# A change to a kernel

A Trainium2 kernel in Tile. Each change is traced through the code before it is run; then its result is given, and at the end why.

## The inputs

From the reference program:

~~~python
D_MODEL = 1024
BATCH = 1
SEQ = 512
DEPTH = 1
MEM_LEN = 256
CONV_CH = 512
CONV_GROUPS = 8
CONV_WIDTH = 3
MOBA_HEADS = 8
MOBA_HEAD_DIM = 64
MOBA_WIDTH = MOBA_HEADS * MOBA_HEAD_DIM
MOBA_BLOCK = 256
MOBA_TOPK = 3
MOBA_QCHUNK = 16
MEM_HEADS = 4
MEM_HEAD_DIM = 128
MEM_WIDTH = MEM_HEADS * MEM_HEAD_DIM
N_BRANCH = 3
IN_SPLITS = [CONV_CH, CONV_CH, CONV_CH, MOBA_WIDTH, MOBA_WIDTH, MOBA_WIDTH, MEM_WIDTH,
             D_MODEL, D_MODEL, D_MODEL]
IN_COLS = sum(IN_SPLITS)
D_FF = 2816
FFN_CONV_WIDTH = 3
EPS = 1e-6
kernel_name = "hybrid_gated_conv_moba_memxattn_block"
_drawn_inputs = setup_inputs
def setup_inputs(seed: int = 0) -> dict:
    key = jax.random.key(seed)
    ks = jax.random.split(key, 24)
    nrm = lambda k, shape, scale: jax.random.normal(k, shape, jnp.float32) * scale
    D = D_MODEL
    return {
        "x": nrm(ks[0], (BATCH, SEQ, D), 1.0),
        "mem": nrm(ks[1], (BATCH, MEM_LEN, D), 1.0),
        "g_mix": 1.0 + nrm(ks[2], (D,), 0.02),
        "w_in": nrm(ks[3], (D, IN_COLS), D ** -0.5),
        "b_gate": nrm(ks[4], (N_BRANCH * D,), 0.02),
        "conv_w": nrm(ks[5], (CONV_WIDTH, CONV_CH), CONV_WIDTH ** -0.5),
        "conv_b": nrm(ks[6], (CONV_CH,), 0.02),
        "moba_q_gain": 1.0 + nrm(ks[7], (MOBA_HEAD_DIM,), 0.02),
        "moba_k_gain": 1.0 + nrm(ks[8], (MOBA_HEAD_DIM,), 0.02),
        "g_mem": 1.0 + nrm(ks[9], (D,), 0.02),
        "w_mem_kv": nrm(ks[10], (D, 2 * MEM_WIDTH), D ** -0.5),
        "memq_gain": 1.0 + nrm(ks[11], (MEM_HEAD_DIM,), 0.02),
        "memk_gain": 1.0 + nrm(ks[12], (MEM_HEAD_DIM,), 0.02),
        "w_br_conv": nrm(ks[13], (CONV_CH, D), CONV_CH ** -0.5),
        "w_br_moba": nrm(ks[14], (MOBA_WIDTH, D), MOBA_WIDTH ** -0.5),
        "w_br_mem": nrm(ks[15], (MEM_WIDTH, D), MEM_WIDTH ** -0.5),
        "w_o": nrm(ks[16], (D, D), D ** -0.5),
        "g_ffn": 1.0 + nrm(ks[17], (D,), 0.02),
        "w_up": nrm(ks[18], (D, 2 * D_FF), D ** -0.5),
        "ffn_conv_w": nrm(ks[19], (FFN_CONV_WIDTH, D_FF), FFN_CONV_WIDTH ** -0.5),
        "ffn_conv_b": nrm(ks[20], (D_FF,), 0.02),
        "w_down": nrm(ks[21], (D_FF, D), D_FF ** -0.5),
    }
def setup_inputs(seed=0):
    import zlib
    import numpy as np
    out = dict(_drawn_inputs(seed))
    spreads = {}
    factors = {'g_mix': 2.931,
     'b_gate': 8.0,
     'conv_b': 21.052,
     'moba_q_gain': 25.127,
     'moba_k_gain': 30.624,
     'g_mem': 8.0,
     'memq_gain': 8.0,
     'memk_gain': 8.0,
     'g_ffn': 14.063,
     'ffn_conv_b': 19.57}
    for name, (base, spread) in spreads.items():
        noise = np.random.default_rng([zlib.crc32(name.encode()), seed]).standard_normal(out[name].shape)
        drawn = base * np.exp(spread * noise) if base else spread * noise
        out[name] = __import__('jax').numpy.asarray(drawn.astype(out[name].dtype))
    for name, factor in factors.items():
        out[name] = (out[name] * factor).astype(out[name].dtype)
    return out
~~~

## The kernel

This version passes the check below.

~~~python
from contextlib import ExitStack
import concourse.bass as bass
import concourse.bass_isa as bass_isa
import concourse.tile as tile
from concourse import mybir
from concourse._compat import with_exitstack
F32 = mybir.dt.float32
FR = mybir.dt.float32r
AF = mybir.ActivationFunctionType
ALU = mybir.AluOpType
RED = bass_isa.ReduceOp
AX = mybir.AxisListType
P = 128
S = 512
D = 1024
KD = D // P
ML = 256
NF = 22
EPS = 1e-6
NEG = -3.0e38
LOOK = 2
AHEAD = 5
NWARM = 16
FAST = frozenset(range(6, 21))
LEAD = 7
SPILL = (14, 15, 16, 17)
PLAN = """
x0 c0 c1 x1 c2 x2 q0 q1 x0 c0 c1 Q0 x1 c2 Q1 c3 x3 x4 q2 c4 x2 q1 c3 Q2 q3 x5 x6 c5 q4 x7 x3 Q3
x4 q2 c4 Q4 q3 x5 Q5 q5 q6 q7 x6 c5 Q6 q4 x7 q5 q6 q7 m0 m1 m2 m3 c6 m4 m5 m6 m7 R0 R0 m0 R0 R0
m1 R0 c7 m2 m3 c6 R0 R0 R0 R0 R0 m4 m5 m6 m7 c7 n0 n1 n2 n3 Q7 Q7 c8 c8 n4 n5 n6 n7 s0 s1 K0 K1
c9 c9 s2 s3 N0 c10 h0 N0 c10 N0 h0 N0 h0 N0 K2 c11 h1 c11 N0 h1 h1 K3 c12 h2 c12 N0 h2 N0 h2 N0
K0 K1 V0 V1 c13 h3 c13 h3 h3 V2 V3 K2 K3 c14 h4 c14 h4 h4 V4 V5 c15 h5 c15 h5 h5 V6 V7 N0 c16 h6
c16 h6 h6 C0 h7 h7 h7
"""
VEC = {}
_c = 0
for _n, _w in (
    ("g_mix", 8), ("g_mem", 8), ("g_ffn", 8), ("b_gate", 24),
    ("conv_w", 12), ("conv_b", 4),
    ("q_gain", 1), ("k_gain", 1), ("mq_gain", 1), ("mk_gain", 1),
    ("f_w", 66), ("f_b", 22),
):
    VEC[_n] = (_c, _w)
    _c += _w
NVEC = _c
T_B, T_C, T_X, T_Q, T_K, T_V, T_QM, T_G = 0, 4, 8, 12, 16, 20, 24, 28
def weight_units():
    u = []
    def inner(m, c, nk):
        u.extend((m, k, c) for k in range(nk))
    def outer(m, cs, nk):
        u.extend((m, k, c) for k in range(nk) for c in cs)
    outer("w_in", range(T_QM, T_QM + 4), KD)
    for c in range(4):
        inner("w_mem_kv", c, KD)
    outer("w_mem_kv", range(4, 8), KD)
    for c in range(4):
        for t in (T_C, T_X, T_B):
            inner("w_in", t + c, KD)
    for p in range(4):
        if p == 3:
            outer("w_in", range(T_V, T_V + 4), KD)
        inner("w_in", T_Q + p, KD)
        inner("w_in", T_K + p, KD)
    for g, m, ahead in ((0, "w_br_conv", 0), (2, "w_br_mem", 0), (1, "w_br_moba", AHEAD)):
        n = max(ahead, 1)
        for j in range(n):
            inner("w_in", T_G + 8 * g + j, KD)
        for j in range(8):
            inner(m, j, 4)
            if n + j < 8:
                inner("w_in", T_G + 8 * g + n + j, KD)
    outer("w_o", range(4), KD)
    for c in range(4, 8):
        inner("w_o", c, KD)
    outer("w_up", (0, NF, 1, NF + 1), KD)
    for f in range(2, NF):
        if f in FAST:
            for ks in (range(4), range(4, KD)):
                for c in (f, NF + f):
                    u.extend(("w_up", k, c) for k in ks)
        else:
            inner("w_up", f, KD)
            inner("w_up", NF + f, KD)
    outer("w_down", range(4), NF)
    for c in range(4, 8):
        inner("w_down", c, NF)
    return u
def piece_sizes(n):
    s = [2, 2, 4]
    while sum(s) < n:
        s.append(min(8, n - sum(s)))
    return s
@with_exitstack
def layer_kernel(ctx: ExitStack, tc: tile.TileContext, xT, memT, vecs, ws, outT):
    nc = tc.nc
    units = weight_units()
    sizes = piece_sizes(len(units))
    cp = ctx.enter_context(tc.tile_pool(name="cp", bufs=1))
    wp = ctx.enter_context(tc.tile_pool(name="wp", bufs=3))
    tp = ctx.enter_context(tc.tile_pool(name="tp", bufs=8))
    ps = ctx.enter_context(tc.tile_pool(name="ps", bufs=1, space=bass.MemoryType.PSUM))
    hp = ctx.enter_context(tc.tile_pool(name="hp", bufs=16))
    mp = ctx.enter_context(tc.tile_pool(name="mp", bufs=8))
    ctx.enter_context(tc.manual_schedule(engines={mybir.EngineType.PE}))
    mid = ctx.enter_context(ExitStack())
    cm = mid.enter_context(tc.tile_pool(name="cm", bufs=1))
    count = [0]
    def nm(s):
        count[0] += 1
        return f"{s}_{count[0]}"
    tmps = [0]
    def tmp(n=S, dt=F32):
        i = tmps[0]
        if i is not None:
            tmps[0] = (i + 1) % 10
            if i >= 8:
                return cm.tile([P, n], dt, tag="tmp", name=nm("tmp"), bufs=2)
        return tp.tile([P, n], dt, tag="tmp", name=nm("tmp"), bufs=8)
    PSB = {"acc": 4, "s": 2, "m": 2}
    def bank(tag="acc"):
        return ps.tile([P, 512], F32, tag=tag, name=nm(tag), bufs=PSB[tag])
    warm = cm.tile([P, ML], FR, name="warm")
    nc.vector.memset(warm.bitcast(F32), 0.0)
    vec = cp.tile([P, NVEC], F32, name="vec")
    nc.scalar.dma_start(vec, vecs)
    def V(name, i=0):
        c = VEC[name][0] + i
        return vec[:, c : c + 1]
    nc.scalar.preload_act_table_set("natural_log_exp_and_others")
    eps = cp.tile([P, 1], F32, name="eps")
    nc.vector.memset(eps, EPS)
    half_b = cp.tile([P, 24], F32, name="half_b")
    tasks = []
    clock = [0]
    def spawn(gen, delay=0):
        tasks.append([clock[0] + delay, gen])
    def advance():
        clock[0] += 1
        for t in list(tasks):
            if t[0] <= clock[0]:
                try:
                    t[0] = clock[0] + next(t[1])
                except StopIteration:
                    tasks.remove(t)
    st = {"u": 0, "left": 0, "off": 0, "loaded": 0, "dram": 0, "cut": 0, "use": 0, "n": 0, "look": 0}
    raws, cuts = {}, {}
    def load_piece():
        i = st["loaded"]
        if i >= len(sizes):
            return
        n = sizes[i]
        raw = wp.tile([P, 8 * P], F32, tag="raw", name=nm("raw"), bufs=3)
        d0 = st["dram"]
        nc.sync.dma_start(
            raw[:, : n * P], ws[d0 : d0 + n * P * P].rearrange("(p c) -> p c", p=P)
        )
        st["dram"] = d0 + n * P * P
        raws[i] = raw
        st["loaded"] = i + 1
    def cut_steps():
        i = st["cut"]
        if i >= len(sizes):
            return
        while st["loaded"] <= i:
            load_piece()
        m = sizes[i] * P
        raw = raws.pop(i)
        hi = wp.tile([P, 8 * P], FR, tag="hi", name=nm("hi"), bufs=3)
        lo = wp.tile([P, 8 * P], FR, tag="lo", name=nm("lo"), bufs=3)
        nc.scalar.activation(hi[:, :m], raw[:, :m], AF.Copy)
        st["cut"] = i + 1
        yield
        nc.vector.tensor_sub(lo[:, :m], raw[:, :m], hi[:, :m].bitcast(F32))
        cuts[i] = (hi, lo)
    def cut_piece():
        for _ in cut_steps():
            pass
    def take(want, n=1):
        for i in range(n):
            assert units[st["u"] + i] == want[i], (units[st["u"] + i], want[i])
        if st["left"] == 0:
            i = st["use"]
            st["use"] = i + 1
            while st["cut"] <= min(i + st["look"], len(sizes) - 1):
                cut_piece()
            while st["loaded"] < min(st["cut"] + 2, len(sizes)):
                load_piece()
            cuts.pop(i - 1, None)
            st["left"], st["off"] = sizes[i], 0
        assert st["left"] >= n
        hi, lo = cuts[st["use"] - 1]
        o = st["off"] * P
        st["off"] += n
        st["left"] -= n
        st["u"] += n
        return hi[:, o : o + n * P], lo[:, o : o + n * P]
    def passed(n):
        st["n"] += n
        while st["n"] >= 4:
            st["n"] -= 4
            advance()
    def mm3(out, l, r, start, stop):
        nc.tensor.matmul(out, l[0], r[0], start=start, stop=False)
        nc.tensor.matmul(out, l[1], r[0], start=False, stop=False)
        nc.tensor.matmul(out, l[0], r[1], start=False, stop=stop)
    def split_steps(dst, src, scale=None):
        hi, lo = dst
        if scale is None:
            nc.scalar.activation(hi, src, AF.Copy)
            yield
            nc.vector.tensor_sub(lo, src, hi.bitcast(F32))
        else:
            nc.scalar.activation(hi, src, AF.Copy, scale=scale)
            yield
            nc.vector.scalar_tensor_tensor(
                lo, src, scale, hi.bitcast(F32), op0=ALU.mult, op1=ALU.subtract
            )
    def split(dst, src, scale=None):
        for _ in split_steps(dst, src, scale):
            pass
    def proj_inner(mat, col, rhs, tag="acc"):
        out = bank(tag)
        nk = len(rhs)
        for k in range(nk):
            mm3(out, take([(mat, k, col)]), rhs[k], k == 0, k == nk - 1)
            if k < nk - 1:
                passed(1)
        return out
    def proj_outer(mat, cols, rhs, tags):
        outs = [bank(t) for t in tags]
        nk = len(rhs)
        for k in range(nk):
            for o, c in zip(outs, cols):
                mm3(o, take([(mat, k, c)]), rhs[k], k == 0, k == nk - 1)
            if k < nk - 1:
                passed(len(cols))
        return outs
    def small(n):
        return tp.tile([P, n], F32, tag=f"ty{n}", name=nm("ty"), bufs=6)
    def fold(dst, src, op):
        nc.vector.tensor_reduce(
            dst, src.rearrange("p (b i) -> p b i", i=32), axis=AX.X, op=op, apply_transpose=True
        )
    def spread(dst, src):
        n = src.shape[-1]
        nc.vector.transpose(
            dst.rearrange("p (b i) -> p b i", i=32),
            src.unsqueeze(2).to_broadcast([src.shape[0], n, 32]),
        )
    def join_steps(part, op, width=P, act=True):
        def shift(n):
            swap = small(part.shape[-1])
            for a in range(0, P, n):
                dst, src = swap[a : a + n, :], part[a ^ n : (a ^ n) + n, :]
                if act:
                    nc.scalar.activation(dst, src, AF.Copy)
                else:
                    nc.vector.tensor_copy(dst, src)
            return swap
        if width == P:
            swap = shift(64)
            yield
            nc.vector.tensor_tensor(part, part, swap, op=op)
            yield
        swap = shift(32)
        yield
        nc.vector.tensor_tensor(part, part, swap, op=op)
    def join(part, op, width=P):
        for _ in join_steps(part, op, width):
            pass
    def root_steps(w, v):
        s = small(v.shape[-1])
        nc.scalar.activation(s, v, AF.Ln, bias=eps)
        nc.scalar.activation(s, s, AF.Exp, scale=-0.5)
        yield
        nc.vector.scalar_tensor_tensor(w, v, EPS, s, op0=ALU.add, op1=ALU.mult)
        yield
        nc.vector.scalar_tensor_tensor(w, w, -0.5, s, op0=ALU.mult, op1=ALU.mult)
        yield
        nc.vector.scalar_tensor_tensor(w, w, 1.5, s, op0=ALU.add, op1=ALU.mult)
    def inv_root(v):
        w = small(v.shape[-1])
        for _ in root_steps(w, v):
            pass
        return w
    def row_steps(out, w, mean):
        part = small(mean.shape[-1] // 32)
        fold(part, mean, ALU.add)
        yield
        yield from join_steps(part, ALU.add, act=False)
        yield
        yield from root_steps(w, part)
        yield
        spread(out, w)
    def head_norm(q, gain, wait):
        n = q.shape[-1]
        sq = tmp()[:, :n]
        nc.scalar.activation(sq, q, AF.Square, scale=P ** -0.5)
        part = small(n // 32)
        fold(part, sq, ALU.add)
        join(part, ALU.add)
        r = inv_root(part)
        yield wait
        rows = tmp()[:, :n]
        spread(rows, r)
        nc.vector.scalar_tensor_tensor(q, q, gain, rows, op0=ALU.mult, op1=ALU.mult)
    yp = mid.enter_context(tc.tile_pool(name="yp", bufs=8))
    att = mid.enter_context(ExitStack())
    vp = att.enter_context(tc.tile_pool(name="vp", bufs=8))
    sp = att.enter_context(tc.tile_pool(name="sp", bufs=2))
    start = ExitStack()
    start.enter_context(
        tc.manual_schedule(
            engines={
                mybir.EngineType.DVE, mybir.EngineType.Activation, mybir.EngineType.SP
            }
        )
    )
    xr, mraw, xs = [], [], []
    def load_x(k):
        xr.append(mp.tile([P, S], F32, tag="mj", name=nm("xr")))
        nc.sync.dma_start(xr[k], xT[:, k, :])
    def load_mem(k):
        mr = vp.tile([P, 2, ML], F32, tag="v", name=nm("mr"))
        nc.sync.dma_start(mr, memT[:, k : k + 2, :])
        mraw.extend([mr[:, 0, :], mr[:, 1, :]])
    for step in "xwwxwxxwxxwxxmwmmm":
        if step == "x":
            load_x(len(xr))
        elif step == "w":
            load_piece()
        else:
            load_mem(len(mraw))
    ss_x = vp.tile([P, S], F32, tag="v", name="ss_x")
    rb = cm.tile([P, S], F32, name="rb")
    spots = [("st", 9)] * 8 + [("ph", 4)] * 3 + [("pl", 4)] * 3 + [("S", 2)] * 2
    spots = iter(spots)
    def spot():
        tag, n = next(spots)
        return sp.tile([P, 1280 if tag == "S" else S], FR, tag=tag, name=nm("xs"), bufs=n)[:, :S]
    junk = bank("s")
    for _ in range(NWARM):
        nc.tensor.matmul(junk[:, :ML], warm[:, :P], warm, start=True, stop=True)
    ss_m = sp.tile([P, ML], F32, tag="mb", name="ss_m", bufs=2)
    rmb = sp.tile([P, ML], F32, tag="mb", name="rmb", bufs=2)
    rmw = cp.tile([P, 8], F32, name="rmw")
    rmcol = cp.tile([P, 2], F32, name="rmcol")
    qacc = [bank("acc") for _ in range(4)]
    mh, hx, qm_n, kk, km, vm = ([] for _ in range(6))
    def x_split(k):
        xs.append((spot(), spot()))
        yield from split_steps(xs[k], xr[k], V("g_mix", k))
    def m_split(k):
        t = yp.tile([P, 2 * ML], FR, tag="yb", name=nm("mh"), bufs=8)
        mh.append((t[:, :ML], t[:, ML:]))
        yield from split_steps(mh[k], mraw[k], V("g_mem", k))
    def x_square(k):
        t = tmp() if k else ss_x
        nc.scalar.activation(t, xr[k], AF.Square, scale=D ** -0.5)
        yield
        if k:
            nc.vector.tensor_add(ss_x, ss_x, t)
    def m_square(k):
        t = tmp()[:, :ML] if k else ss_m
        nc.scalar.activation(t, mraw[k], AF.Square, scale=D ** -0.5)
        if k:
            nc.gpsimd.tensor_add(ss_m, ss_m, t)
        yield
    def q_scale(i):
        q = yp.tile([P, S], F32, tag="yr", name=nm("qmn"), bufs=7)
        nc.vector.tensor_mul(q, qacc[i], rb)
        qm_n.append(q)
        yield
    def h_steps(k):
        hl = tuple(hp.tile([P, S], FR, tag="h", name=nm("h")) for _ in range(2))
        nc.vector.scalar_tensor_tensor(
            xr[k], xr[k], V("g_mix", k), rb, op0=ALU.mult, op1=ALU.mult
        )
        yield
        hx.append(hl)
        yield from split_steps(hl, xr[k])
    def qm(k):
        for c in range(4):
            if k == KD - 1 and c == 2:
                yield
            mm3(qacc[c], take([("w_in", k, T_QM + c)]), xs[k], k == 0, k == KD - 1)
        yield
    def mem_k(c):
        acc = bank("s" if c < 2 else "acc")
        for k in range(KD):
            mm3(acc[:, :ML], take([("w_mem_kv", k, c)]), mh[k], k == 0, k == KD - 1)
        kk.append(tmp()[:, :ML])
        yield
        nc.scalar.activation(kk[c], acc[:, :ML], AF.Copy)
    vacc = []
    def mem_v(k):
        if k == 0:
            vacc.extend(bank("acc") for _ in range(2))
        w = take([("w_mem_kv", k, 4 + c) for c in range(4)], 4)
        for t in range(2):
            l = tuple(a[:, t * P : (t + 1) * P] for a in mh[k])
            mm3(vacc[t], l, w, k == 0, k == KD - 1)
        yield
    first = []
    def conv_c(i):
        first.append(proj_inner("w_in", T_C, xs))
        yield
    begin = {
        "x": x_split, "m": m_split, "q": x_square, "n": m_square, "h": h_steps,
        "c": lambda i: cut_steps(), "Q": qm, "K": mem_k, "V": mem_v, "C": conv_c, "s": q_scale,
        "R": lambda i: row_steps(rb, small(16), ss_x), "N": lambda i: row_steps(rmb, rmw, ss_m),
    }
    steps = {}
    for step in PLAN.split():
        if step not in steps:
            steps[step] = begin[step[0]](int(step[1:]))
        next(steps[step], None)
    st["look"] = LOOK
    start.close()
    nc.vector.tensor_scalar_mul(
        half_b, vec[:, VEC["b_gate"][0] : VEC["b_gate"][0] + 24], 0.5
    )
    def mem_values():
        for a in range(4):
            r = slice(32 * a, 32 * a + 32)
            nc.scalar.activation(rmcol[r, :], rmw[r, a:8:4], AF.Copy)
        for t in range(2):
            hl = tuple(vp.tile([P, S], FR, tag="v", name=nm("vm")) for _ in range(2))
            split(hl, vacc[t], rmcol[:, t : t + 1])
            vm.append(hl)
        yield 1
    spawn(mem_values(), 1)
    def mem_key(i):
        t = vp.tile([P, 2 * ML], FR, tag="v", name=nm("km"))
        hl = (t[:, :ML], t[:, ML : 2 * ML])
        km.append(hl)
        nc.vector.tensor_mul(kk[i], kk[i], rmb)
        yield from head_norm(kk[i], V("mk_gain"), 2)
        split(hl, kk[i])
    for i in range(4):
        spawn(mem_key(i), 2 + 4 * i)
    y_mem = []
    def mem_head(i):
        qh = (
            sp.tile([P, S], FR, tag="st", name=nm("qmh"), bufs=9),
            sp.tile([P, S], FR, tag="st", name=nm("qml"), bufs=9),
        )
        yield from head_norm(qm_n[i], V("mq_gain"), 4)
        split(qh, qm_n[i])
        yield 4
        sb = sp.tile([P, 1280], F32, tag="S", name=nm("S"), bufs=2)
        for t in range(2):
            acc = bank("s")
            l = tuple(a[:, t * P : (t + 1) * P] for a in km[i])
            mm3(acc, l, qh, True, True)
            nc.scalar.activation(sb[:, t * S : (t + 1) * S], acc, AF.Copy)
        mx = tmp()
        nc.vector.tensor_max(mx, sb[:, :S], sb[:, S : 2 * S])
        mb = sp.tile([P, S], F32, tag="mb", name=nm("mb"), bufs=2)
        nc.gpsimd.partition_all_reduce(mb, mx, P, RED.max)
        pr = []
        for t in range(2):
            a = sb[:, t * S : (t + 1) * S]
            nc.vector.tensor_sub(a, a, mb)
            nc.scalar.activation(a, a, AF.Exp, scale=128.0 ** -0.5)
            hl = tuple(
                sp.tile([P, S], FR, tag=g, name=nm(g), bufs=4) for g in ("ph", "pl")
            )
            split(hl, a)
            pr.append(hl)
        nc.vector.tensor_add(mx, sb[:, :S], sb[:, S : 2 * S])
        part = small(16)
        fold(part, mx, ALU.add)
        join(part, ALU.add)
        nc.vector.reciprocal(part, part)
        yield 6
        acc = bank("m")
        for t in range(2):
            l = tuple(a[:, i * P : (i + 1) * P] for a in vm[t])
            mm3(acc, l, pr[t], t == 0, t == 1)
        y = yp.tile([P, S], F32, tag="yr", name=nm("ymem"), bufs=7)
        s = tmp()
        spread(s, part)
        nc.vector.tensor_mul(y, acc, s)
        y_mem.append(y)
    for i in range(4):
        spawn(mem_head(i), 1 + 7 * i)
    def conv3(u, w, b):
        t = tmp()
        nc.scalar.activation(t, u[:, 0:S], AF.Identity, bias=b, scale=w[0])
        nc.vector.scalar_tensor_tensor(t, u[:, 1 : S + 1], w[1], t, op0=ALU.mult, op1=ALU.add)
        nc.vector.scalar_tensor_tensor(t, u[:, 2 : S + 2], w[2], t, op0=ALU.mult, op1=ALU.add)
        return t
    y_conv = []
    for c in range(4):
        src = xs if c == 0 else hx
        cc = tmp()
        if c == 0:
            nc.vector.tensor_mul(cc, first[0], rb)
            nc.vector.tensor_mul(cc, cc, rb)
        else:
            nc.scalar.activation(cc, proj_inner("w_in", T_C + c, src), AF.Copy)
        passed(1)
        acc = proj_inner("w_in", T_X + c, src)
        u = tp.tile([P, S + 2], F32, tag="u", name=nm("u"), bufs=2)
        nc.gpsimd.memset(u[:, 0:2], 0.0)
        nc.vector.tensor_mul(u[:, 2 : S + 2], acc, cc)
        t = conv3(u, [V("conv_w", 4 * i + c) for i in range(3)], V("conv_b", c))
        passed(1)
        acc = proj_inner("w_in", T_B + c, src)
        if c == 0:
            nc.vector.tensor_mul(t, t, rb)
        nc.vector.tensor_mul(t, acc, t)
        hl = tuple(yp.tile([P, S], FR, tag="yb", name=nm("yc"), bufs=8) for _ in range(2))
        split(hl, t)
        y_conv.append(hl)
        passed(1)
    qkn = [[None, None] for _ in range(4)]
    def halves(j):
        return slice(64 * j, 64 * j + 64), slice(64 - 64 * j, 128 - 64 * j)
    def pair(p):
        part = small(32)
        for i, first in enumerate((T_Q, T_K)):
            t = mp.tile([P, S], F32, tag="mj", name=nm("qkn"))
            qkn[p][i] = t
            acc = proj_inner("w_in", first + p, hx)
            nc.scalar.activation(t, acc, AF.Copy)
            sq = tmp()
            nc.scalar.activation(sq, acc, AF.Square, scale=64.0 ** -0.5)
            fold(part[:, 16 * i : 16 * i + 16], sq, ALU.add)
            passed(1)
        join(part, ALU.add, 64)
        r = inv_root(part)
        for i, gain in enumerate(("q_gain", "k_gain")):
            rows = tmp()
            spread(rows, r[:, 16 * i : 16 * i + 16])
            t = qkn[p][i]
            nc.vector.scalar_tensor_tensor(t, t, V(gain), rows, op0=ALU.mult, op1=ALU.mult)
    vt = []
    def values():
        accs = [bank("acc") for _ in range(4)]
        for k in range(KD):
            w = take([("w_in", k, T_V + c) for c in range(4)], 4)
            for t in range(4):
                l = tuple(a[:, t * P : (t + 1) * P] for a in hx[k])
                mm3(accs[t], l, w, k == 0, k == KD - 1)
            if k < KD - 1:
                passed(4)
        for t in range(4):
            tiles = []
            for i in range(2):
                w = vp.tile([P, S], FR, tag="v", name=nm("v"))
                vw = w.rearrange("p (q b c) -> p q b c", q=2, b=4)
                src = accs[t][:, 256 * i : 256 * i + 256]
                src = src.rearrange("p (q j c) -> p q j c", q=2, j=2)
                with tc.high_priority():
                    split((vw[:, :, 0:4:3, :], vw[:, :, 1:3, :]), src)
                tiles.append(w)
            vt.append(tiles)
        passed(4)
    OFF = (0, 512, 896, 1152)
    pairs, qs = {}, {}
    def moba_head(h):
        p, j = divmod(h, 2)
        own, oth = halves(j)
        kn = qkn[p][1][own, :]
        if j == 0:
            qs[p] = tuple(
                sp.tile([P, S], FR, tag="st", name=nm(n), bufs=9)
                for n in ("qh", "ql", "qh", "ql")
            )
            split(qs[p][:2], qkn[p][0])
            for a, b in zip(qs[p][:2], qs[p][2:]):
                for dst, src in (
                    (b[own, :], a[oth, :]), (b[oth, :], a[oth, :]), (a[oth, :], a[own, :])
                ):
                    nc.sync.dma_start(dst.bitcast(F32), src.bitcast(F32))
        q_hi, q_lo = qs[p][2 * j : 2 * j + 2]
        k2 = sp.tile([P, S], FR, tag="st", name=nm("k2"), bufs=9)
        nc.scalar.activation(k2[own, :], kn, AF.Copy)
        nc.vector.tensor_sub(k2[oth, :], kn, k2[own, :].bitcast(F32))
        yield 5
        sb = sp.tile([P, 1280], F32, tag="S", name=nm("S"), bufs=2)
        for t in range(4):
            q0 = min(P * t, 256)
            n = S - q0
            acc = bank("s")
            l = k2[:, t * P : (t + 1) * P]
            nc.tensor.matmul(acc[:, :n], l, q_hi[:, q0:], start=True, stop=False)
            nc.tensor.matmul(acc[:, :n], l, q_lo[:, q0:], start=False, stop=True)
            w = S - P * t
            nc.scalar.activation(sb[:, OFF[t] : OFF[t] + w], acc[:, n - w : n], AF.Copy)
            dg = sb[:, OFF[t] : OFF[t] + P]
            nc.gpsimd.affine_select(
                dg, dg, pattern=[[1, P]], compare_op=ALU.is_ge, fill=NEG,
                base=0, channel_multiplier=-1,
            )
            if t == 1:
                yield 1
        mx = tmp()
        nc.vector.tensor_copy(mx[:, 0:P], sb[:, 0:P])
        nc.vector.tensor_max(mx[:, P:], sb[:, P:S], sb[:, OFF[1] : OFF[1] + 384])
        for t in (2, 3):
            c = slice(P * t, S)
            nc.vector.tensor_max(mx[:, c], mx[:, c], sb[:, OFF[t] : OFF[t] + S - P * t])
        mb = sp.tile([P, S], F32, tag="mb", name=nm("mb"), bufs=2)
        nc.gpsimd.partition_all_reduce(mb, mx, P, RED.max)
        acc = None
        for t in range(4):
            w = S - P * t
            q0 = min(P * t, 256)
            n = S - q0
            a = sb[:, OFF[t] : OFF[t] + w]
            nc.vector.tensor_sub(a, a, mb[:, P * t :])
            nc.scalar.activation(a, a, AF.Exp, scale=0.125)
        for t in range(4):
            w = S - P * t
            q0 = min(P * t, 256)
            n = S - q0
            a = sb[:, OFF[t] : OFF[t] + w]
            hl = tuple(
                sp.tile([P, S], FR, tag=g, name=nm(g), bufs=4) for g in ("ph", "pl")
            )
            if w < n:
                for b in hl:
                    nc.gpsimd.memset(b[:, : n - w].bitcast(F32), 0.0)
            split(tuple(b[:, n - w : n] for b in hl), a)
            if t > 0:
                c = slice(P * t, S)
                nc.vector.tensor_add(sb[:, c], sb[:, c], a)
            if t == 3:
                part = small(16)
                fold(part, sb[:, :S], ALU.add)
                join(part, ALU.add)
                nc.vector.reciprocal(part, part)
            if t in (1, 3):
                yield 6 if t == 1 else 1
            else:
                last = hl
                continue
            if acc is None:
                acc = bank("m")
            for i, x in ((t - 1, last), (t, hl)):
                c0 = 256 * (p % 2) + P * j
                l = vt[i][p // 2][:, c0 : c0 + P]
                i0 = min(P * i, 256)
                for b in x:
                    nc.tensor.matmul(
                        acc[:, i0:], l, b[:, : S - i0],
                        start=i == 0 and b is x[0], stop=i == 3 and b is x[1],
                    )
        if j == 0:
            y = yp.tile([P, S], F32, tag="yr", name=nm("ym"), bufs=7)
            pairs[p] = (y, tmp())
        y, lt = pairs[p]
        nc.scalar.activation(y[own, :], acc[oth, :], AF.Copy)
        nc.vector.tensor_add(y[own, :], y[own, :], acc[own, :])
        spread(lt[own, :], part[own, :])
        if j == 1:
            nc.vector.tensor_mul(y, y, lt)
    for p in range(4):
        if p == 3:
            values()
        pair(p)
        if p == 0:
            for h in range(8):
                spawn(moba_head(h), 11 + 76 * h // 10)
    merged = [None] * 8
    def gate(g, j, z):
        acc = proj_inner("w_in", T_G + 8 * g + j, hx)
        i = 8 * g + j
        nc.scalar.activation(z, acc, AF.Tanh, bias=half_b[:, i : i + 1], scale=0.5)
        passed(1)
    def branch(g, mat, y, last=None, zs=()):
        zs = list(zs)
        for j in range(8):
            if len(zs) == 0:
                zs.append(tmp())
                gate(g, 0, zs[0])
            z = zs[j]
            acc = proj_inner(mat, j, y)
            if merged[j] is None:
                merged[j] = mp.tile([P, S], F32, tag="mj", name=nm("mj"))
                nc.vector.scalar_tensor_tensor(
                    merged[j], z, 1.0, acc, op0=ALU.add, op1=ALU.mult
                )
            else:
                nc.vector.scalar_tensor_tensor(z, z, 1.0, acc, op0=ALU.add, op1=ALU.mult)
                nc.vector.tensor_add(merged[j], merged[j], z)
            if last is not None:
                last(j)
            passed(1)
            if len(zs) < 8:
                zs.append(tmp())
                gate(g, len(zs) - 1, zs[-1])
    def split_y(src):
        out = []
        for a in src:
            hl = tuple(yp.tile([P, S], FR, tag="yb", name=nm("yb"), bufs=8) for _ in range(2))
            split(hl, a)
            out.append(hl)
        return out
    branch(0, "w_br_conv", y_conv)
    branch(2, "w_br_mem", split_y(y_mem))
    zs = []
    for j in range(AHEAD):
        zs.append(yp.tile([P, S], F32, tag="yr", name=nm("z"), bufs=7) if j < 3 else tmp())
        gate(1, j, zs[j])
    while tasks:
        advance()
    y_moba = split_y([pairs[p][0] for p in range(4)])
    att.close()
    op = mid.enter_context(tc.tile_pool(name="op", bufs=16))
    xres = op.tile([P, KD, S], F32, tag="xres", name="xres", bufs=1)
    nc.sync.dma_start(xres, xT)
    mg = []
    def merged_done(j):
        hl = tuple(op.tile([P, S], FR, tag="mg", name=nm("mg")) for _ in range(2))
        split(hl, merged[j], 0.5)
        mg.append(hl)
    branch(1, "w_br_moba", y_moba, merged_done, zs)
    x2, h2 = [], []
    ss_2 = yp.tile([P, S], F32, tag="yr", name="ss_2", bufs=7)
    dp = ctx.enter_context(tc.tile_pool(name="dp", bufs=1, space=bass.MemoryType.DRAM))
    x2d = dp.tile([KD, P, S], F32, name="x2d")
    md = {f: dp.tile([P, S], F32, name=f"md{f}") for f in SPILL}
    def residual(acc, k):
        x = mp.tile([P, S], F32, tag="mj", name=nm("x2"))
        nc.vector.tensor_add(x, acc, xres[:, k, :])
        hl = tuple(hp.tile([P, S], FR, tag="h", name=nm("h2")) for _ in range(2))
        split(hl, x, V("g_ffn", k))
        nc.sync.dma_start(x2d[k], x)
        x2.append(x)
        h2.append(hl)
        if k == 0:
            nc.scalar.activation(ss_2, x, AF.Square, scale=D ** -0.5)
        else:
            sq = tmp()
            nc.scalar.activation(sq, x, AF.Square, scale=D ** -0.5)
            nc.vector.tensor_add(ss_2, ss_2, sq)
    for k, acc in enumerate(proj_outer("w_o", range(4), mg, ["acc"] * 4)):
        residual(acc, k)
    for c in range(4, 8):
        residual(proj_inner("w_o", c, mg, tag="s"), c)
    mid.close()
    tmps[0] = None
    H = S // 2
    KH = KD // 2
    fm = ctx.enter_context(tc.tile_pool(name="fm", bufs=NF - 8 - len(SPILL), reuse_waits="tile"))
    fast = ExitStack()
    fs = fast.enter_context(tc.tile_pool(name="fs", bufs=1, reuse_waits="tile"))
    r2b = fs.tile([P, 2 * S], F32, tag="sx", name="r2b", bufs=3)[:, :S]
    mf = {}
    def taps(f):
        return [V("f_w", NF * i + f) for i in range(3)], V("f_b", f)
    up = ExitStack()
    up.enter_context(
        tc.manual_schedule(
            engines={
                mybir.EngineType.DVE, mybir.EngineType.Activation, mybir.EngineType.SP,
                mybir.EngineType.Pool,
            }
        )
    )
    steps = []
    jobs = {}
    now = [-1]
    def at(i, job):
        jobs.setdefault(max(i, now[0] + 1), []).append(job)
    def later(gen, wait=1):
        def go():
            if next(gen, "end") is None:
                at(now[0] + 1, go)
        if wait:
            at(now[0] + wait, go)
        else:
            go()
    assert st["left"] == 0 and st["cut"] == st["use"] + 2 and st["loaded"] == st["cut"] + 2
    base = st["cut"]
    done = {-1}
    PLACES = 6
    ends = [-1, -1, -1, -1, 3, 7]
    wanted = []
    cutn = [0]
    n_up = 2 * (NF - 2) + 2
    def load_next():
        while st["loaded"] - base < n_up:
            i = st["loaded"]
            m = i - base
            if m % 2 == 0:
                pool, before, bufs = fs, m - 4 if m > 4 else -1, 2
            else:
                pool, before, bufs = wp, {3: -1, 5: -1, 7: 0, 9: 1}.get(m, m - 8), 1
                if m % 8 == 3:
                    pool = fs
            if before not in done:
                break
            if pool is fs:
                tag = ("ra", "rb")[m % 2]
                raw = fs.tile([P, 8 * P], F32, tag=tag, name=nm(tag), bufs=bufs)
                d0 = st["dram"]
                nc.sync.dma_start(raw, ws[d0 : d0 + 8 * P * P].rearrange("(p c) -> p c", p=P))
                st["dram"] = d0 + 8 * P * P
                raws[i] = raw
                st["loaded"] = i + 1
            else:
                load_piece()
    def raw_done(i):
        done.add(i)
        load_next()
    def place(n):
        i = cutn[0]
        cutn[0] = i + 1
        pool = fs if i % PLACES in (1, 2, 3) else wp
        return tuple(
            pool.tile([P, 8 * P], FR, tag=t, name=nm(t), bufs=3)[:, :n] for t in ("hi", "lo")
        )
    def cut_at(users, src, raw=None, by_dma=False, lead=LEAD, known=None):
        out = []
        def high():
            a = src()
            n = a.shape[-1]
            out.extend(place(n))
            nc.scalar.activation(out[0], a, AF.Copy)
            if not by_dma:
                return
            nc.scalar.activation(out[1], a, AF.Copy, scale=-1.0)
            for c in range(0, n, 4 * P):
                c = slice(c, c + 4 * P)
                nc.gpsimd.dma_start(out[1][:, c], a[:, c], accum_op=ALU.add)
            if raw is not None:
                raw_done(raw)
        def low():
            nc.vector.tensor_sub(out[1], src(), out[0].bitcast(F32))
            if raw is not None:
                raw_done(raw)
        def put(h):
            if known:
                known(h)
            at(h, high)
            if not by_dma:
                at(h + 1, low)
        wanted.append((users, lead, put))
        return out
    def cut_raw(i, users, by_dma=False, lead=LEAD):
        return cut_at(users, lambda: raws[base + i], i, by_dma, lead)
    def put_cuts():
        pos = {key: i for i, (key, _, _) in enumerate(steps)}
        asked = []
        for users, lead, put in wanted:
            p = [pos[u] for u in users]
            asked.append((min(p) - lead, max(p), put))
        h = 0
        for early, last, put in sorted(asked, key=lambda a: a[0]):
            h = max(h, early, ends[-PLACES] + 1)
            ends.append(last)
            put(h)
    def blocks(hl, k, n=1):
        return tuple(a[:, k * P : (k + n) * P] for a in hl)
    accs = []
    def outer_step(w, k, i):
        def go():
            if not accs:
                accs.extend(bank("acc") for _ in range(4))
            for j in (i, i + 1):
                mm3(accs[j], blocks(w, 4 * (k % 2) + j), h2[k], k == 0, k == KD - 1)
        return go
    at(0, lambda: nc.scalar.preload_act_table_set("natural_log_exp_and_others"))
    for i in range(4):
        users = [("o", k, j) for k in (2 * i, 2 * i + 1) for j in (0, 2)]
        w = list(cuts.pop(base - 2 + i)) if i < 2 else cut_raw(i - 2, users, lead=8)
        for o, k, j in users:
            steps.append(((o, k, j), outer_step(w, k, j), None))
    chain = row_steps(r2b, small(16), ss_2)
    def factors(n):
        for _ in range(n):
            next(chain, None)
    at(0, lambda: factors(6))
    at(1, lambda: factors(9))
    hn = [None] * KD
    def norm(k):
        nc.vector.scalar_tensor_tensor(
            x2[k], x2[k], V("g_ffn", k), r2b, op0=ALU.mult, op1=ALU.mult
        )
    def norm_split(k):
        hn[k] = tuple(hp.tile([P, S], FR, tag="h", name=nm("hn")) for _ in range(2))
        split(hn[k], x2[k])
    for k in range(KD):
        at(2 + k // 2, lambda k=k: norm(k))
        at(max(6 + k // 2, 2 * k + 2), lambda k=k: norm_split(k))
    def taps_of(f, u, b):
        ws, bias = taps(f)
        t = tmp()
        nc.scalar.activation(t, u[:, 0:S], AF.Identity, bias=bias, scale=ws[0])
        yield
        for i in (1, 2):
            nc.vector.scalar_tensor_tensor(
                t, u[:, i : S + i], ws[i], t, op0=ALU.mult, op1=ALU.add
            )
        yield
        nc.scalar.activation(t, t, AF.Silu)
        yield
        gate_up(f, b, t)
    def gate_up(f, b, t):
        if f in SPILL:
            nc.vector.tensor_mul(t, b, t)
            nc.sync.dma_start(md[f], t)
            mf[f] = None
            return
        n = sum(m is not None for m in mf.values())
        pool, tag = (fm, "mf") if n < NF - 8 - len(SPILL) else (mp, "mj")
        m = pool.tile([P, S], F32, tag=tag, name=nm("mf"))
        nc.vector.tensor_mul(m, b, t)
        mf[f] = m
    us = [tp.tile([P, S + 2], F32, tag="u", name=nm("u"), bufs=2) for _ in range(2)]
    for u in us:
        nc.gpsimd.memset(u[:, 0:2], 0.0)
    def padded():
        us.append(us.pop(0))
        return us[-1]
    def first_pairs():
        for f in range(2):
            u, b = padded(), tmp()
            nc.vector.tensor_mul(u[:, 2 : S + 2], accs[2 * f], r2b)
            nc.vector.tensor_mul(b, accs[2 * f + 1], r2b)
            later(taps_of(f, u, b), 0)
    at(16, first_pairs)
    sums = [[] for _ in range(4)]
    raw_sums = {}
    def sum_rows(k):
        if k % 2 == 0:
            raw_sums[k] = [tmp() for _ in range(4)]
        top, low, c = x2[k], x2[k + KH], slice(H * (k % 2), H * (k % 2) + H)
        t1, t2, t3, t4 = (r[:, c] for r in raw_sums[k & ~1])
        nc.vector.tensor_sub(t1, top[:, H:], top[:, :H])
        nc.vector.tensor_sub(t2, low[:, H:], t1)
        yield
        nc.vector.tensor_sub(t3, low[:, H:], top[:, H:])
        nc.vector.tensor_sub(t4, low[:, :H], t2)
    def sum_split(k, n):
        hl = tuple(fs.tile([P, S], FR, tag="t", name=nm("t"), bufs=16) for _ in range(2))
        split(hl, raw_sums[k][n])
        sums[n].extend(tuple(a[:, H * i : H * i + H] for a in hl) for i in range(2))
    for k in range(KH):
        later_at = 24 + 8 * (k // 2) + 2 * (k % 2)
        at(later_at, lambda k=k: later(sum_rows(k), 0))
    for k in range(0, KH, 2):
        for n in range(4):
            at(28 + 4 * k + n, lambda k=k, n=n: sum_split(k, n))
    def rows(k0, c0):
        return [tuple(a[:, c0 : c0 + H] for a in hn[k]) for k in range(k0, k0 + KH)]
    def plain_pair(f):
        tags = ("acc", "acc") if f % 2 else ("s", "m")
        ws, bias = taps(f)
        box = {}
        def mms(w, h, j):
            def go():
                if j == 0:
                    box[h] = bank(tags[h])
                for k in (2 * j, 2 * j + 1):
                    mm3(box[h], blocks(w, k), hn[k], k == 0, k == KD - 1)
            return go
        def conv():
            acc, t = box[0], tmp()
            box["t"] = t
            nc.scalar.activation(t, acc, AF.Identity, bias=bias, scale=ws[2])
            yield
            for i in (1, 2):
                nc.vector.scalar_tensor_tensor(
                    t[:, i:], acc[:, : S - i], ws[2 - i], t[:, i:], op0=ALU.mult, op1=ALU.add
                )
            yield
            nc.scalar.activation(t, t, AF.Silu)
        for h in range(2):
            users = [(f, h, j) for j in range(4)]
            by_dma = f < min(FAST) and (h == 1 or f < 4)
            w = cut_raw(2 * (f - 2) + 2 + h, users, by_dma, LEAD + 4 if by_dma else LEAD)
            after = (lambda: later(conv(), 0), lambda: gate_up(f, box[1], box["t"]))[h]
            for j in range(4):
                steps.append(((f, h, j), mms(w, h, j), after if j == 3 else None))
    def fast_pair(f):
        tags = ("acc",) * 3 if f % 2 else ("s", "m", "s")
        i1 = 2 * (f - 2) + 2
        n = KH * P
        q = {}
        def sums_1():
            r1, r2 = raws[base + i1], raws[base + i1 + 1]
            q["sx"] = fs.tile([P, 2 * n], F32, tag="sx", name=nm("sx"), bufs=3)
            nc.vector.tensor_sub(q["sx"][:, n:], r1[:, :n], r1[:, n:])
            nc.gpsimd.dma_start(r1[:, n:], r2[:, n:], accum_op=ALU.add)
        def sums_2():
            nc.vector.tensor_sub(q["sx"][:, :n], raws[base + i1 + 1][:, n:], q["sx"][:, n:])
        def sums_4():
            sx = q["sx"]
            nc.vector.tensor_sub(sx[:, :n], raws[base + i1 + 1][:, :n], sx[:, :n])
        def use(*names):
            return [(f, p) for p in names]
        w2 = cut_raw(i1 + 1, use("P4", "P2"), by_dma=True, lead=LEAD + 3)
        w1 = cut_at(
            use("P1", "P5"), lambda: raws[base + i1], i1, lead=LEAD - 1,
            known=lambda h: at(h - 6, sums_1),
        )
        wx = cut_at(use("P6", "P7"), lambda: q["sx"], known=lambda h: at(h - 2, sums_2))
        w4 = cut_at(use("P3"), lambda: q["sx"][:, :n], known=lambda h: at(h - 2, sums_4))
        def go(name, l, o, r, tag=None):
            def mms():
                if tag:
                    q[name] = bank(tag)
                for k in range(KH):
                    w = blocks(l, o + k)
                    for x, (a, b) in enumerate(
                        ((w[0], r()[k][0]), (w[1], r()[k][0]), (w[0], r()[k][1]))
                    ):
                        nc.tensor.matmul(
                            q[name][:, :H], a, b, start=bool(tag) and k == 0 and x == 0,
                            stop=k == KH - 1 and x == 2, skip_group_check=not tag,
                        )
            return mms
        def p1_done():
            q["v"] = tmp()
            nc.scalar.activation(q["v"][:, :H], q["y"][:, :H], AF.Copy)
        def p6_done():
            nc.scalar.activation(q["v"][:, H:], q["y"][:, :H], AF.Copy)
        def p7_done():
            q["b"] = tmp()
            nc.scalar.activation(q["b"][:, H:], q["y"][:, :H], AF.Copy)
            at(now[0] + 1, lambda: nc.vector.tensor_add(
                q["b"][:, H:], q["w"][:, :H], q["b"][:, H:]
            ))
        def p4_done():
            nc.scalar.activation(q["b"][:, :H], q["y"][:, :H], AF.Copy)
        def p2_done():
            q["u"] = padded()
            nc.vector.tensor_add(q["u"][:, 2 : H + 2], q["x"][:, :H], q["v"][:, :H])
        def p3_done():
            nc.vector.tensor_add(q["u"][:, H + 2 :], q["w"][:, :H], q["v"][:, H:])
            later(taps_of(f, q["u"], q["b"]), 0)
        return {
            "P1": (go("y", w1, 0, lambda: rows(0, 0), tags[0]), p1_done),
            "P5": (go("w", w1, KH, lambda: sums[0], tags[1]), None),
            "P6": (go("y", wx, 0, lambda: sums[1]), p6_done),
            "P7": (go("y", wx, KH, lambda: sums[2]), p7_done),
            "P4": (go("y", w2, KH, lambda: sums[3]), p4_done),
            "P2": (go("x", w2, 0, lambda: rows(KH, 0), tags[2]), p2_done),
            "P3": (go("w", w4, 0, lambda: rows(KH, H)), p3_done),
        }
    for f in range(2, min(FAST)):
        plain_pair(f)
    between = [steps.pop(), steps.pop()]
    run = sorted(FAST)
    for f in run:
        these = fast_pair(f)
        def step(name, who=None):
            who = who or these
            return ((f if who is these else f - 1, name), *who[name])
        steps.extend((step("P1"), step("P5")))
        steps.append(between.pop() if f == run[0] else step("P4", before))
        steps.append(step("P6"))
        if f > run[0]:
            steps.append(step("P2", before))
        steps.append(between.pop() if f == run[0] else step("P3", before))
        steps.append(step("P7"))
        before = these
    steps.extend((step("P2"), step("P4"), step("P3")))
    end = len(steps)
    last = [cut_raw(n_up - 2 + i, [("end", i)]) for i in range(2)]
    steps.extend(((("end", i // 4), None, None) for i in range(8)))
    put_cuts()
    del steps[end:]
    load_next()
    while jobs or now[0] < end - 1:
        now[0] += 1
        for job in jobs.pop(now[0], ()):
            job()
        if now[0] < end:
            _, go, after = steps[now[0]]
            go()
            if after:
                after()
    up.close()
    fast.close()
    i = base + n_up - 2
    cuts.update({i: tuple(last[0]), i + 1: tuple(last[1])})
    st.update(u=st["u"] + 8 * (2 * NF - 2), use=i, cut=i + 2, look=1)
    conv_acc = proj_inner("w_up", NF - 1, hn, tag="s")
    ws_, bias = taps(NF - 1)
    t = tmp()
    nc.scalar.activation(t, conv_acc, AF.Identity, bias=bias, scale=ws_[2])
    for i in (1, 2):
        nc.vector.scalar_tensor_tensor(
            t[:, i:], conv_acc[:, : S - i], ws_[2 - i], t[:, i:], op0=ALU.mult, op1=ALU.add
        )
    nc.scalar.activation(t, t, AF.Silu)
    gate_up(NF - 1, proj_inner("w_up", 2 * NF - 1, hn, tag="m"), t)
    st["look"] = LOOK
    fd = ctx.enter_context(tc.tile_pool(name="fd", bufs=2 * NF - 16, reuse_waits="tile"))
    mlp = []
    for f in SPILL:
        mf[f] = fd.tile([P, S], F32, tag="mf", name=nm("mf"), bufs=len(SPILL))
        nc.sync.dma_start(mf[f], md[f])
    for f in range(NF):
        pool, tag = (fd, "m") if f < NF - 8 else (hp, "h")
        hl = tuple(pool.tile([P, S], FR, tag=tag, name=nm("m")) for _ in range(2))
        split(hl, mf[f])
        mlp.append(hl)
    def stream(c):
        x = tmp()
        nc.sync.dma_start(x, x2d[c])
        return x
    def finish(acc, c, o, cols=slice(0, S)):
        nc.vector.tensor_add(o[:, cols], acc[:, cols], o[:, cols])
        nc.sync.dma_start(outT[c * P : (c + 1) * P, cols], o[:, cols])
    outs = [stream(c) for c in range(4)]
    for c, acc in enumerate(proj_outer("w_down", range(4), mlp, ["acc"] * 4)):
        finish(acc, c, outs[c])
    for c in range(4, 7):
        o = stream(c)
        finish(proj_inner("w_down", c, mlp, tag="s"), c, o)
    parts = [(bank(), slice(0, S // 2)), (bank(), slice(S // 2, S))]
    head = NF - 8
    o = stream(7)
    ws = []
    for k in range(NF):
        ws.append(take([("w_down", k, 7)]))
        if k < head:
            for acc, cols in parts:
                mm3(acc[:, cols], ws[k], tuple(a[:, cols] for a in mlp[k]), k == 0, False)
    for acc, cols in parts:
        for k in range(head, NF):
            mm3(acc[:, cols], ws[k], tuple(a[:, cols] for a in mlp[k]), False, k == NF - 1)
        finish(acc, 7, o, cols)
def kernel(**inputs):
    import numpy as np
    import concourse.bacc as bacc
    from concourse.bass_utils import run_bass_kernel_spmd
    a = {n: np.asarray(v) for n, v in inputs.items()}
    def chunks(v):
        return v.reshape(-1, P).T
    vec = np.concatenate(
        [
            chunks(a["g_mix"]), chunks(a["g_mem"]), chunks(a["g_ffn"]), chunks(a["b_gate"]),
            chunks(a["conv_w"].reshape(-1)), chunks(a["conv_b"]),
            np.tile(a["moba_q_gain"], 2)[:, None], np.tile(a["moba_k_gain"], 2)[:, None],
            a["memq_gain"][:, None], a["memk_gain"][:, None],
            chunks(a["ffn_conv_w"].reshape(-1)), chunks(a["ffn_conv_b"]),
        ],
        axis=1,
    )
    units = weight_units()
    ws = np.empty(len(units) * P * P, np.float32)
    pos = u = 0
    for n in piece_sizes(len(units)):
        dst = ws[pos : pos + n * P * P].reshape(P, n, P)
        for i in range(n):
            m, k, c = units[u + i]
            dst[:, i, :] = a[m][k * P : (k + 1) * P, c * P : (c + 1) * P]
        pos += n * P * P
        u += n
    def chan_major(v):
        return v[0].T.reshape(KD, P, -1).transpose(1, 0, 2)
    arrays = {
        "xT": chan_major(a["x"]), "memT": chan_major(a["mem"]), "vecs": vec, "ws": ws,
    }
    arrays = {n: np.ascontiguousarray(v) for n, v in arrays.items()}
    nc = bacc.Bacc("TRN2", target_bir_lowering=False, num_devices=1)
    args = [
        nc.dram_tensor(n, v.shape, mybir.dt.from_np(v.dtype), kind="ExternalInput").ap()
        for n, v in arrays.items()
    ]
    args.append(nc.dram_tensor("outT", (D, S), F32, kind="ExternalOutput").ap())
    with tile.TileContext(nc, schedule_with_timeline_sim=True) as tc:
        layer_kernel(tc, *args)
    r = run_bass_kernel_spmd(nc, [arrays], core_ids=[0])
    return np.ascontiguousarray(r.results[0]["outT"].T)[None]
~~~

## The check

Each version is built for the chip and then run in the instruction-level simulator with its race detector on. The run must end, and the outputs must be finite and agree with the reference within bounds. A version can fail by a data race, a semaphore race, a deadlock, NaN or inf, wrong values, a read of memory that it has not written, or a refusal by the build. The simulator fills memory that was never written with NaN and refuses most reads of bytes that still belong to an earlier tile. Tile gives a tile its slot at its first write; tiles of one tag take their slots in the order in which the code first writes them, while other ready work may be reordered; a deadlock over slots is found when the kernel is built.

## Change 1, to the kernel above

~~~diff
--- before.py
+++ after.py
@@ -20,7 +20,7 @@
 NEG = -3.0e38
 LOOK = 2
 AHEAD = 5
-NWARM = 16
+NWARM = 20
 FAST = frozenset(range(6, 21))
 LEAD = 7
 SPILL = (14, 15, 16, 17)
@@ -122,11 +122,14 @@
         return ps.tile([P, 512], F32, tag=tag, name=nm(tag), bufs=PSB[tag])
     warm = cm.tile([P, ML], FR, name="warm")
     nc.vector.memset(warm.bitcast(F32), 0.0)
+    head = VEC["g_mix"][1]
+    vec0 = cp.tile([P, head], F32, name="vec0")
+    nc.scalar.dma_start(vec0, vecs[:, :head])
     vec = cp.tile([P, NVEC], F32, name="vec")
-    nc.scalar.dma_start(vec, vecs)
+    nc.scalar.dma_start(vec[:, head:], vecs[:, head:])
     def V(name, i=0):
         c = VEC[name][0] + i
-        return vec[:, c : c + 1]
+        return (vec0 if c < head else vec)[:, c : c + 1]
     nc.scalar.preload_act_table_set("natural_log_exp_and_others")
     eps = cp.tile([P, 1], F32, name="eps")
     nc.vector.memset(eps, EPS)
@@ -150,7 +153,7 @@
         if i >= len(sizes):
             return
         n = sizes[i]
-        raw = wp.tile([P, 8 * P], F32, tag="raw", name=nm("raw"), bufs=3)
+        raw = tmp() if i < 3 else wp.tile([P, 8 * P], F32, tag="raw", name=nm("raw"), bufs=3)
         d0 = st["dram"]
         nc.sync.dma_start(
             raw[:, : n * P], ws[d0 : d0 + n * P * P].rearrange("(p c) -> p c", p=P)
@@ -325,7 +328,7 @@
         mr = vp.tile([P, 2, ML], F32, tag="v", name=nm("mr"))
         nc.sync.dma_start(mr, memT[:, k : k + 2, :])
         mraw.extend([mr[:, 0, :], mr[:, 1, :]])
-    for step in "xwwxwxxwxxwxxmwmmm":
+    for step in "xwwxwxwxxwxxwxmmmm":
         if step == "x":
             load_x(len(xr))
         elif step == "w":
~~~

### Trace

Step 1. The diff, hunk by hunk.
- Hunk 1: `NWARM` 16 → 20; four more warm-up matmuls into `junk` (PSUM tag "s").
- Hunk 2: new tile `vec0` [128, 8] fp32 in `cp`; the one `vec` DMA becomes two on the ScalarE queue; `V` picks `vec0` for columns below `head`; new name `head`.
- Hunk 3: weight pieces 0, 1, 2 land in `tmp()` tiles (tag "tmp", [128, 512]) instead of `wp` tag "raw"; the counter `tmps[0]` and the count of "raw" tiles both shift by 3.
- Hunk 4: the order of the start-up loads changes.

Step 2. Hunk 1. The line is `nc.tensor.matmul(junk[:, :ML], warm[:, :P], warm, start=True, stop=True)`. Each matmul is its own group, and `warm` is memset to zero beforehand. Nothing reads `junk`. Later users of its "s" slot wait on the tile's release as they did at 16.

Step 3. Hunk 2, who writes what is read. `VEC["g_mix"]` is (0, 8), so `head` = 8. NVEC = 8+8+8+24+12+4+4+66+22 = 156. `vec0` gets `vecs[:, :8]`; `vec[:, 8:156]` gets `vecs[:, 8:]`, at the same column numbers. Does anything read `vec[:, 0:8]`, now never written?
- `V("g_mix", k)`, k = 0..7: c = 0..7 < 8, from `vec0`.
- `V("g_mem", 0)`: c = 8, from `vec`, written.
- The only direct read is `vec[:, VEC["b_gate"][0] : VEC["b_gate"][0] + 24]`, columns 24..47, written.
Both DMAs are plain fp32 copies DRAM → SBUF with contiguous runs of 32 and 592 bytes. The unwritten columns are never read.

Step 4. The name `head`. `V` is a closure and reads `head` when called. The kernel's tail rebinds it: `head = NF - 8` = 14. A later `V` call with c in 8..13 would index past `vec0`'s 8 columns. After that line come `stream(7)`, `take`, `mm3` and `finish`; none calls `V`. `take` runs `cut_piece` and `load_piece` but not `advance`, and `tasks` was emptied by `while tasks: advance()`. The last `V` call is `taps(NF - 1)`, before the rebinding, so every call sees 8.

Step 5. Hunk 3, shapes. `piece_sizes` starts [2, 2, 4], so n·P = 256, 256, 512 columns; the tmp tile has 512. `load_piece` writes `raw[:, : n * P]` and `cut_steps` reads `raw[:, :m]` with m = `sizes[i] * P`, the same range. Piece 3 (1024 columns) fails `i < 3` and goes to `wp`. The dtype is F32 in both. No pool grows except by `vec0`, 32 bytes per partition, with no new tag in `tp`.

Step 6. Hunk 4, counts. The new string "xwwxwxwxxwxxwxmmmm" has 8 x, 6 w, 4 m. The old "xwwxwxxwxxwxxmwmmm" has 8 x, 6 w, 4 m as well. Six loads against `bufs=3`: in the old code pieces 3..5 waited on the SP queue for cuts c0..c2. Now pieces 0..2 take tp "tmp" slots and pieces 3..5 take the three "raw" slots, so no start-up load waits on a slot. `st["loaded"]` is 6 at the start of PLAN in both versions, so the assert on `st["cut"]` and `st["loaded"]` in the FFN is unaffected.

Step 7. Slots of "tmp" during PLAN, where DVE, ScalarE, SP and PE run in the code's order. `tmp()` sends indices 0..7 to `tp` (8 slots) and 8, 9 to `cm` (2 slots).
- Indices 0, 1, 2: pieces 0..2, tp tiles 1..3.
- `x_square` q1..q5: indices 3..7, tp tiles 4..8 (q0 uses `ss_x`).
- q6, q7: indices 8, 9, in `cm`.
- `m_square` n1..n7: indices 0..6, tp tiles 9..15.
Tile 9 needs a release among tiles 1..8. The raw pieces are last read by `nc.vector.tensor_sub(lo...)` at the second c0, c1, c2, early in PLAN's first line. The q temporaries are read at the second q1..q5, all before "n1". Then kk0 takes index 7 (tp), kk1 and kk2 indices 8, 9 (`cm`), kk3 index 0 (tp). n's temporaries are freed by `nc.gpsimd.tensor_add(ss_m, ss_m, t)`. `proj_inner` at C0 takes no tmp. No write in PLAN waits on a later reader.

Step 8. `cm` now holds kk1 and kk2, which are long-lived, where the old phase put other tiles there. Does a later `cm` tile wait in a cycle? Trace after PLAN, counter at 1.
- C0 called `passed(1)` seven times: clock 1, `st["n"]` = 3. `mem_key(i)` is due at 3, 7, 11, 15; `mem_head(i)` at 2, 9, 16, 23.
- cc0 takes 1. Clock 2: `mem_head(0)` sq 2. Clock 3: `mem_key(0)` sq 3. conv t takes 4. Clock 5: rows 5. Clock 6: rows 6. Clock 7: `mem_key(1)` sq 7.
- cc1 takes 8, in `cm`, traced at clock 7. It needs kk1's slot. kk1's last read, `split(hl, kk[1])`, is traced at clock 9, after cc1's write.
That split needs only ScalarE and DVE work plus rows. Rows at clock 9 takes index 9, also in `cm`, and is needed to finish kk1. Both `cm` slots hold kk1 and kk2, and cc1 must be written first.

Step 9. Check of step 8's order. The tile is created by `cc = tmp()` before `proj_inner`, so the clock at that moment decides the index. Units passed for c = 0: 1 (n=4, clock 2), 7 (clock 3, n=3), 1 (clock 4), 7 (clock 5, n=3), 1 (clock 6). So cc1 is created at clock 6, not 7, and takes index 7 (tp). Its projection reaches clock 7: `mem_key(1)` sq takes 8 (`cm`). It is written after `nc.vector.tensor_mul(kk[1], kk[1], rmb)` and reads kk1: `nc.scalar.activation(sq, q, AF.Square, ...)` with q = kk[1].

Step 10. Can that sq get a `cm` slot? The two slots hold kk1 and kk2. kk1 is released only after its normalisation, which needs sq. kk2 is released after `mem_key(2)`. Continue: clock 8 nothing; clock 9, in task order `mem_key(1)` rows takes 9 (`cm`), `mem_head(1)` sq takes 0. `mem_key(2)` at clock 11 and 13 draws among the next indices: clock 10 (end of c=1's middle `passed`): conv t 1 first, then `mem_head(0)` mx 2; clock 11 sq 3; cc2 4 at clock 12; clock 13 `mem_key(2)` rows 5. All are in tp, so kk2's chain does not need `cm`. It needs tp slots, `small` tiles and its "v" tile.

Step 11. But tiles of one tag are first written in code order. `small(8)` uses tag "ty8": `mem_key(1)`'s `part` precedes `mem_key(2)`'s. `fold(part, sq, ALU.add)` for key 1 needs its sq, which waits for a `cm` slot. Key 2's `part` must be written after key 1's, so kk2 cannot be normalised and released first. The "v" tag gives the same order for km1 before km2. The cycle: sq(key 1) needs kk1 or kk2 freed; kk1 needs sq; kk2 needs its ty8 tile, which follows key 1's, which needs sq. In the old phase kk0..kk3 had indices 4..7, all in the 8-slot pool.

Step 12. The "raw" count in the FFN shifts too; three slots rotate by release, and this lies after the cycle.

Step 13. Weighing. Hunks 1, 2 and 4 close. Hunk 3 shifts `tmps` by 3, puts kk1 and kk2 in both `cm` slots, and sends `mem_key(1)`'s sq to the same two slots. Even a count off by one leaves sq or rows of key 1 at index 8 or 9. The cycle holds on every schedule and should be found at build as a deadlock over slots.

Verdict before the run: it deadlocks (chance of passing: 7 in 100).

### Result

The version deadlocked.

~~~text
DeadlockException: Deadlock detected!
Tile tmp_189_896 (needed by I-897, InstActivation from kernel.py::302) is waiting for a slot of tag 'tmp' of pool 'cm' (bufs=2); all of that tag's slots are held by tmp_110_542, tmp_95_483.
Tile u_909_4533 (needed by I-4535, InstMemset from kernel.py::921) is waiting for a slot of tag 'u' of pool 'tp' (bufs=2); all of that tag's slots are held by u_253_1193, u_295_1385.
Tile hi_287_1318 (needed by I-1320, InstActivation from kernel.py::174) is waiting for a slot of tag 'hi' of pool 'wp' (bufs=3); all of that tag's slots are held by hi_237_1098, hi_243_1140, hi_267_1235.
Tile raw_294_1359 (needed by I-1360, InstDMACopy from kernel.py::158) is waiting for a slot of tag 'raw' of pool 'wp' (bufs=3); all of that tag's slots are held by raw_245_1144, raw_269_1239, raw_289_1322.
If the tiles on a line above must be live at the same time, raise bufs= for their tag or give some of them another tag.
  line 1175, in kernel: with tile.TileContext(nc, schedule_with_timeline_sim=True) as tc:
~~~

## Trying a fix

Steps 9 to 11 found this fault. `tmp_189_896`, likely the `sq` of `mem_key(1)`, waits for pool 'cm' (bufs=2), held by `tmp_95_483` and `tmp_110_542`, likely kk1 and kk2. The patch must keep the early pieces from moving `tmps[0]`.

~~~diff
--- before.py
+++ after.py
@@ -154,5 +154,6 @@
             return
         n = sizes[i]
-        raw = tmp() if i < 3 else wp.tile([P, 8 * P], F32, tag="raw", name=nm("raw"), bufs=3)
+        pool, tag, cols, bufs = (tp, "tmp", S, 8) if i < 3 else (wp, "raw", 8 * P, 3)
+        raw = pool.tile([P, cols], F32, tag=tag, name=nm("raw"), bufs=bufs)
         d0 = st["dram"]
         nc.sync.dma_start(
~~~

Pieces 0 to 2 still land in `tp` slots, but the counter starts PLAN at 0, so kk0 to kk3 get indices 4 to 7 again, outside `cm`. The pieces and q1 to q7 make ten tiles for eight slots; the cuts c0 to c2 release three before q6 is written. No pool grows. The remaining risk is a fault elsewhere in the change that the deadlock hid, such as the split `vec`; it looks small. Chance of passing: 90 in 100.

The patched version passed the check.

The run bears out the forecast: with the counter left alone, the build ends without the deadlock and the whole check passes; the patched version was not run on a chip. The patch cures the fault. It gives up no part of the change: pieces 0 to 2 still leave the "raw" tag, and they borrow three of the eight `tp` slots until their cuts. `NWARM`, `vec0` and the load order passed together, none tested alone.

## Why change 1 failed

By the check's stated rule, tiles of one tag are first written in code order, so a first write that cannot happen yet holds back the first writes of all later tiles of its tag. Here that rule closes the way out through kk2: key 2's "ty8" tile comes after key 1's. In the passing kernel, `kk.append(tmp()[:, :ML])` drew only indices that lead to the eight-slot `tp`, which protected these lines.

On a chip. The build stops while the instructions are being ordered, so no program exists and nothing reaches a chip.

The trace in hindsight. Steps 9 to 11 decided it.

Step 8 was false in "cc1 takes 8, in `cm`": cc1 is created at clock 6 and takes index 7, in `tp`. The same step's "Clock 7: `mem_key(1)` sq 7" was false too: that sq takes index 8, in `cm`, because cc1 took 7 before it. Step 9 corrected both. Step 8's "It needs kk1's slot" and "cc1 must be written first" fall with the first: cc1 takes no `cm` slot, so the cycle does not run through it.

Step 12 left the shifted "raw" count open; the patched version has the same shift and passes. It also keeps the `NWARM`, `vec0` and load-order edits that steps 2, 3, 4 and 6 closed.

To carry over. When a change adds or removes calls to a helper that deals tiles to pools by a rotating counter, renumber every later call. Check whether long-lived tiles now fill the small pool while a temporary that they depend on needs a slot there.
